# SBUF slot tags for the mixed rows and the output-projection weights, and the place where the second half's rows are split

A Trainium2 kernel in Tile, reviewed for correctness before it was run.

## The reference

~~~python
import jax, jax.numpy as jnp
from jax import lax
import numpy as np
D_MODEL = 1024
BATCH = 1
SEQ = 1024
DEPTH = 1
CHUNK = 64
LEFT_CHUNKS = 8
BAND = (LEFT_CHUNKS + 1) * CHUNK
ATT_HEAD_DIM = 64
ATT_HEADS = D_MODEL // 128
ATT_WIDTH = ATT_HEADS * ATT_HEAD_DIM
REL_CLIP = 128
CONV_CH = D_MODEL // 4
CONV_K = 3
SG_WIDTH = D_MODEL // 4
SG_GROUPS = 4
SG_GROUP_DIM = SG_WIDTH // SG_GROUPS
SG_BLOCK = 128
GROUP_DIM = 64
MIX_WIDTH = ATT_WIDTH + CONV_CH + SG_WIDTH
N_GROUPS = MIX_WIDTH // GROUP_DIM
IN_WIDTH = 3 * ATT_WIDTH + 3 * CONV_CH + 2 * SG_WIDTH
D_FF = 4 * D_MODEL
EPS = 1e-6
kernel_name = "hybrid_chunk_attn_gconv_gmlp_trunk"
def rms_norm(x, g):
    xf = x.astype(jnp.float32)
    y = xf * lax.rsqrt(jnp.mean(xf * xf, axis=-1, keepdims=True) + EPS)
    return (y * g.astype(jnp.float32)).astype(x.dtype)
def layer_norm(x, g, b):
    xf = x.astype(jnp.float32)
    mu = jnp.mean(xf, axis=-1, keepdims=True)
    var = jnp.mean(jnp.square(xf - mu), axis=-1, keepdims=True)
    y = (xf - mu) * lax.rsqrt(var + EPS)
    return (y * g.astype(jnp.float32) + b.astype(jnp.float32)).astype(x.dtype)
def chunked_rel_attention(q, k, v, rel_bias):
    b, s, h, dh = q.shape
    n_c = s // CHUNK
    qc = q.reshape(b, n_c, CHUNK, h, dh)
    pad = ((0, 0), (LEFT_CHUNKS, 0), (0, 0), (0, 0), (0, 0))
    kp = jnp.pad(k.reshape(b, n_c, CHUNK, h, dh), pad)
    vp = jnp.pad(v.reshape(b, n_c, CHUNK, h, dh), pad)
    kb = jnp.stack([kp[:, j:j + n_c] for j in range(LEFT_CHUNKS + 1)], axis=2).reshape(b, n_c, BAND, h, dh)
    vb = jnp.stack([vp[:, j:j + n_c] for j in range(LEFT_CHUNKS + 1)], axis=2).reshape(b, n_c, BAND, h, dh)
    rel = jnp.arange(CHUNK)[:, None] + LEFT_CHUNKS * CHUNK - jnp.arange(BAND)[None, :]
    idx = jnp.clip(rel, -REL_CLIP, REL_CLIP) + REL_CLIP
    bias = rel_bias.astype(jnp.float32)[:, idx]
    key_chunk = jnp.arange(n_c)[:, None] - LEFT_CHUNKS + jnp.arange(BAND)[None, :] // CHUNK
    valid = key_chunk >= 0
    scores = jnp.einsum('bnqhd,bnkhd->bnhqk', qc, kb).astype(jnp.float32) * (dh ** -0.5)
    scores = scores + bias[None, None]
    scores = jnp.where(valid[None, :, None, None, :], scores, jnp.float32(-1e30))
    p = jax.nn.softmax(scores, axis=-1).astype(v.dtype)
    out = jnp.einsum('bnhqk,bnkhd->bnqhd', p, vb)
    return out.reshape(b, s, h * dh)
def gated_short_conv(bg, cg, xh, conv_w):
    z = cg * xh
    s = z.shape[1]
    zp = jnp.pad(z, ((0, 0), (CONV_K - 1, 0), (0, 0)))
    y = sum(zp[:, j:j + s] * conv_w[j] for j in range(CONV_K))
    return bg * y
def spatial_gating(u, v, ln_g, ln_b, sg_w, sg_b):
    b, s, _ = u.shape
    u = jax.nn.gelu(u, approximate=False)
    v = layer_norm(jax.nn.gelu(v, approximate=False), ln_g, ln_b)
    vb = v.reshape(b, s // SG_BLOCK, SG_BLOCK, SG_GROUPS, SG_GROUP_DIM)
    mask = jnp.tril(jnp.ones((SG_BLOCK, SG_BLOCK), dtype=sg_w.dtype))
    ws = sg_w * mask[None]
    mixed = jnp.einsum('gts,bnsgc->bntgc', ws, vb) + sg_b.T[None, None, :, :, None]
    return u * mixed.reshape(b, s, SG_WIDTH)
def setup_inputs(seed: int = 0) -> dict:
    key = jax.random.key(seed)
    ks = jax.random.split(key, 16)
    f32 = jnp.float32
    nrm = lambda k, shp, sc: jax.random.normal(k, shp, f32) * sc
    return {
        "x": nrm(ks[0], (BATCH, SEQ, D_MODEL), 1.0),
        "mix_norm_g": 1.0 + nrm(ks[1], (DEPTH, D_MODEL), 0.02),
        "w_in": nrm(ks[2], (DEPTH, D_MODEL, IN_WIDTH), D_MODEL ** -0.5),
        "rel_bias": nrm(ks[3], (DEPTH, ATT_HEADS, 2 * REL_CLIP + 1), 0.1),
        "conv_w": nrm(ks[4], (DEPTH, CONV_K, CONV_CH), CONV_K ** -0.5),
        "sg_ln_g": 1.0 + nrm(ks[5], (DEPTH, SG_WIDTH), 0.02),
        "sg_ln_b": nrm(ks[6], (DEPTH, SG_WIDTH), 0.02),
        "sg_w": nrm(ks[7], (DEPTH, SG_GROUPS, SG_BLOCK, SG_BLOCK), 0.5 * SG_BLOCK ** -0.5),
        "sg_b": 1.0 + nrm(ks[8], (DEPTH, SG_GROUPS, SG_BLOCK), 0.02),
        "group_norm_g": 1.0 + nrm(ks[9], (DEPTH, MIX_WIDTH), 0.02),
        "w_out": nrm(ks[10], (DEPTH, MIX_WIDTH, D_MODEL), 0.5 * MIX_WIDTH ** -0.5),
        "mlp_norm_g": 1.0 + nrm(ks[11], (DEPTH, D_MODEL), 0.02),
        "w_up": nrm(ks[12], (DEPTH, D_MODEL, D_FF), D_MODEL ** -0.5),
        "w_down": nrm(ks[13], (DEPTH, D_FF, D_MODEL), 0.5 * D_FF ** -0.5),
        "final_norm_g": 1.0 + nrm(ks[14], (D_MODEL,), 0.02),
    }
def reference(x, mix_norm_g, w_in, rel_bias, conv_w, sg_ln_g, sg_ln_b, sg_w, sg_b,
              group_norm_g, w_out, mlp_norm_g, w_up, w_down, final_norm_g):
    b, s, _ = x.shape
    cuts = np.cumsum([ATT_WIDTH, ATT_WIDTH, ATT_WIDTH, CONV_CH, CONV_CH, CONV_CH, SG_WIDTH])
    for l in range(DEPTH):
        n = rms_norm(x, mix_norm_g[l])
        proj = jnp.einsum('bsd,de->bse', n, w_in[l])
        q, k, v, bg, cg, xh, su, sv = jnp.split(proj, cuts, axis=-1)
        shp = (b, s, ATT_HEADS, ATT_HEAD_DIM)
        y_a = chunked_rel_attention(q.reshape(shp), k.reshape(shp), v.reshape(shp), rel_bias[l])
        y_b = gated_short_conv(bg, cg, xh, conv_w[l])
        y_c = spatial_gating(su, sv, sg_ln_g[l], sg_ln_b[l], sg_w[l], sg_b[l])
        mixed = jnp.concatenate([y_a, y_b, y_c], axis=-1)
        g = group_norm_g[l].reshape(N_GROUPS, GROUP_DIM)
        mixed = rms_norm(mixed.reshape(b, s, N_GROUPS, GROUP_DIM), g).reshape(b, s, MIX_WIDTH)
        x = x + jnp.einsum('bse,ed->bsd', mixed, w_out[l])
        hdn = jnp.einsum('bsd,df->bsf', rms_norm(x, mlp_norm_g[l]), w_up[l])
        hdn = jnp.square(jax.nn.relu(hdn))
        x = x + jnp.einsum('bsf,fd->bsd', hdn, w_down[l])
    return rms_norm(x, final_norm_g)
_first_inputs = setup_inputs
def setup_inputs(seed=0):
    import zlib
    import numpy as np
    out = dict(_first_inputs(seed))
    spreads = {}
    factors = {'mix_norm_g': 3.411,
     'sg_ln_g': 8.0,
     'sg_ln_b': 8.0,
     'sg_b': 8.0,
     'group_norm_g': 6.056,
     'mlp_norm_g': 5.096,
     'final_norm_g': 2.876}
    for name, (base, spread) in spreads.items():
        noise = np.random.default_rng([zlib.crc32(name.encode()), seed]).standard_normal(out[name].shape)
        drawn = base * np.exp(spread * noise) if base else spread * noise
        out[name] = __import__('jax').numpy.asarray(drawn.astype(out[name].dtype))
    for name, factor in factors.items():
        out[name] = (out[name] * factor).astype(out[name].dtype)
    return out
_narrow_inputs = setup_inputs
def setup_inputs(seed=0):
    out = dict(_narrow_inputs(seed))
    wider = {'sg_ln_g': 12.0, 'sg_ln_b': 12.0, 'sg_b': 12.0, 'final_norm_g': 3.25}
    for name, times in wider.items():
        mean = out[name].mean()
        out[name] = (mean + times * (out[name] - mean)).astype(out[name].dtype)
    return out
_drawn_inputs = setup_inputs
def setup_inputs(seed=0):
    import zlib
    import numpy as np
    out = dict(_drawn_inputs(seed))
    spreads = {}
    factors = {}
    for name, (base, spread) in spreads.items():
        noise = np.random.default_rng([zlib.crc32(name.encode()), seed]).standard_normal(out[name].shape)
        drawn = base * np.exp(spread * noise) if base else spread * noise
        out[name] = __import__('jax').numpy.asarray(drawn.astype(out[name].dtype))
    for name, factor in factors.items():
        out[name] = (out[name] * factor).astype(out[name].dtype)
    return out
~~~

## The kernel before

This version deadlocked:

~~~text
DeadlockException: Deadlock detected!
Tile woh7_4328 (needed by I-4330, InstActivation from kernel.py::43) is waiting for a slot of tag 'VY' of pool 'L' (bufs=10); all of that tag's slots are held by woh1_4316, woh6_4322, wol1_4317, wol6_4323, ya0_1407, ya1_2101, ya2_2818, ya3_3512, yb0_3793, yb1_4160.
Tile o012_4476 (needed by I-4484, InstMatmult from kernel.py::57) is waiting for a slot of tag 'b' of pool 'psB' (bufs=6); all of that tag's slots are held by o000_4358, o001_4359, o002_4360, o003_4361, o010_4474, o011_4475.
Tile xr00_4459 (needed by I-4460, InstDMACopy from kernel.py::571) is waiting for a slot of tag 'wr' of pool 'W' (bufs=3); all of that tag's slots are held by gmlp_4356, wr_o2_4332, wr_o7_4326.
If the tiles on a line above must be live at the same time, raise bufs= for their tag or give some of them another tag.
  line 668, in kernel: with tile.TileContext(nc) as tc:
~~~

~~~python
from contextlib import ExitStack
import concourse.bass as bass
import concourse.tile as tile
from concourse import mybir
from concourse._compat import with_exitstack
from concourse.masks import make_identity
F32 = mybir.dt.float32
F32R = mybir.dt.float32r
AF = mybir.ActivationFunctionType
ALU = mybir.AluOpType
AX = mybir.AxisListType
PSUM = bass.MemoryType.PSUM
P = 128
T = 1024
D = 1024
NT = T // P
NK = D // P
HD = 64
NH = 8
CLIP = 128
EPS = 1e-6
NEG = -1e30
HALF = 512
C_V, C_BG, C_CG, C_XH, C_SU = 1024, 1536, 1792, 2048, 2304
NF = 4096 // P
TUNE = {"rate": [[0] * 16, [0] * 16, [0] * 16, [2] * 16], "a": 1, "pool": 0, "defer": 1, "drain": 1}
@with_exitstack
def trunk(ctx, tc, x, mix_g, w_in, rb_rev, conv_w, sg_ln_g, sg_ln_b, sg_w, sg_b,
          gn_g, w_out, mlp_g, w_up, w_down, fin_g, out):
    nc = tc.nc
    V, A, G, PE = nc.vector, nc.scalar, nc.gpsimd, nc.tensor
    load = nc.sync.dma_start
    const = ctx.enter_context(tc.tile_pool(name="const", bufs=1))
    W = ctx.enter_context(tc.tile_pool(name="W", bufs=2))
    L = ctx.enter_context(tc.tile_pool(name="L", bufs=1))
    sm = ctx.enter_context(tc.tile_pool(name="sm", bufs=8))
    SLOTS = {"N": 16, "QK": 6, "QC": 2, "VY": 10}
    def big(tag, shape, dt, name):
        return L.tile(shape, dt, tag=tag, bufs=SLOTS[tag], name=name)
    def raw_tile(shape, name):
        return W.tile(shape, F32, tag="wr", bufs=3, name=name)
    def split(raw, hi, lo):
        A.activation(hi, raw, AF.Copy)
        V.tensor_tensor(lo, raw, hi.bitcast(F32), op=ALU.subtract)
    def split_bg(raw, hi, lo):
        A.activation(hi, raw, AF.Copy)
        (G if TUNE["pool"] else V).tensor_tensor(lo, raw, hi.bitcast(F32), op=ALU.subtract)
    def load_w(src, name, raw=None, split=split):
        if raw is None:
            raw = raw_tile([P, NK, P], f"wr_{name}")
        load(raw, src.rearrange("(k p) m -> p k m", p=P))
        hi = W.tile([P, NK, P], F32R, tag="wh", name=f"wh_{name}")
        lo = W.tile([P, NK, P], F32R, tag="wl", name=f"wl_{name}")
        split(raw, hi, lo)
        return hi, lo
    def mm3(ps, sh, sl, mh, ml, start, stop):
        PE.matmul(ps, lhsT=sh, rhs=mh, start=start, stop=False)
        PE.matmul(ps, lhsT=sh, rhs=ml, start=False, stop=False)
        PE.matmul(ps, lhsT=sl, rhs=mh, start=False, stop=stop)
    ident = const.tile([P, P], F32, name="ident")
    make_identity(nc, ident)
    eps_t = const.tile([P, 1], F32, name="eps_t")
    G.memset(eps_t, EPS)
    mhalf = const.tile([P, 16], F32, name="mhalf")
    G.memset(mhalf, -0.5)
    cols = const.tile([P, 20], F32, name="cols")
    gneg = const.tile([P, 8], F32, name="gneg")
    ones = const.tile([P, P], F32R, name="ones")
    dram = ctx.enter_context(tc.tile_pool(name="dram", bufs=1, space=bass.MemoryType.DRAM))
    toep = dram.tile([NH, P, 384], F32, name="toep")
    def rstd_of(ss, n, scale):
        ms = sm.tile([P, 16], F32, tag="ms", name="ms")
        V.tensor_scalar(ms[:, :n], ss, scale, EPS, op0=ALU.mult, op1=ALU.add)
        r = sm.tile([P, 16], F32, tag="rs", name="rs")
        G.tensor_tensor(r[:, :n], ms[:, :n], mhalf[:, :n], op=ALU.pow)
        return r[:, :n]
    def rms_rows(src, g_bc, dst):
        ss = sm.tile([P, 1], F32, tag="ss", name="ss")
        A.activation(dst, src, AF.Square, accum_out=ss)
        r = rstd_of(ss, 1, 1.0 / D)
        V.scalar_tensor_tensor(dst, src, r, g_bc, op0=ALU.mult, op1=ALU.mult)
    class Rows:
        def __init__(self, name, tags):
            self.name = name
            self.tags = tags
            self.h = {}
            self.l = {}
        def alloc(self, hf, kp):
            if (hf, kp) not in self.h:
                tag = self.tags(hf, kp)
                self.h[hf, kp] = big(tag, [P, 2, HALF], F32R, f"{self.name}h{hf}{kp}")
                self.l[hf, kp] = big(tag, [P, 2, HALF], F32R, f"{self.name}l{hf}{kp}")
        def put(self, hf, kp, sl, ps):
            h, l = self.h[hf, kp], self.l[hf, kp]
            A.activation(h[:, :, sl], ps, AF.Copy)
            V.tensor_tensor(l[:, :, sl], ps, h.bitcast(F32)[:, :, sl], op=ALU.subtract)
        def hi(self, hf, k):
            return self.h[hf, k // 2][:, k % 2, :]
        def lo(self, hf, k):
            return self.l[hf, k // 2][:, k % 2, :]
    mixed = Rows("mx", lambda hf, kp: "QK" if kp == 3 else "QC" if (hf, kp) == (0, 0) else "N")
    attn = ExitStack()
    AP_ = attn.enter_context(tc.tile_pool(name="att", bufs=2))
    psA = attn.enter_context(tc.tile_pool(name="psA", bufs=2, space=PSUM, reuse_waits="tile"))
    ring = {"tags": ["acc"], "i": 0}
    def acc_tile(name, tag=None):
        if tag is None:
            ring["i"] += 1
            tag = ring["tags"][ring["i"] % len(ring["tags"])]
        return psA.tile([P, 1024 if tag == "S" else HALF], F32, tag=tag, bufs=2,
                        name=name)[:, :HALF]
    def tmp(name, dt=F32, m=HALF):
        return AP_.tile([P, HALF], dt, tag="tmp", bufs=4, name=name)[:, :m]
    def wide(name):
        return psA.tile([P, 1024], F32, tag="S", bufs=2, name=name)
    n = Rows("n", lambda hf, kp: "N")
    v2 = {}
    gmix = big("VY", [P, D], F32, "gmix")
    def load_moving(c0, m, name, place):
        kk = 1024 // m
        out_ = []
        for j in range(NK // kk):
            raw = raw_tile([P, kk, m], f"wr_{name}{j}")
            load(raw, w_in[j * kk * P:(j + 1) * kk * P, c0:c0 + m].rearrange("(k p) m -> p k m", p=P))
            hi, lo = place(j, kk, m)
            split(raw, hi, lo)
            out_ += [(hi[:, i, :], lo[:, i, :]) for i in range(kk)]
        return out_
    def place_w(name):
        return lambda j, kk, m: (W.tile([P, kk, m], F32R, tag="wh", name=f"{name}h{j}"),
                                 W.tile([P, kk, m], F32R, tag="wl", name=f"{name}l{j}"))
    def place_v(j, kk, m):
        if j == 3:
            return place_w("wv")(j, kk, m)
        return [big("QK", [P, kk, m], F32R, f"wv{a}{j}") for a in "hl"]
    def token_proj(t, ws, m, name):
        hf, sl = t // 4, slice((t % 4) * P, (t % 4 + 1) * P)
        ps = acc_tile(name)[:, :m]
        for k in range(NK):
            mm3(ps, n.hi(hf, k)[:, sl], n.lo(hf, k)[:, sl], ws[k][0], ws[k][1],
                k == 0, k == NK - 1)
        return ps
    ring["tags"] = ["acc", "PT", "acc"]
    vf = []
    for t in range(NT):
        hf, sl = t // 4, slice((t % 4) * P, (t % 4 + 1) * P)
        for kp in range(4):
            n.alloc(hf, kp)
        xt = raw_tile([P, D], f"x{t}")
        load(xt, x[t * P:(t + 1) * P, :])
        if t == 0:
            load(gmix, mix_g.partition_broadcast(P))
        xn = big("VY", [P, D], F32, f"xn{t}")
        rms_rows(xt, gmix, xn)
        ps = wide(f"xT{t}").rearrange("p (k m) -> p k m", k=NK)
        for k in range(NK):
            PE.transpose(ps[:, k, :], xn[:, k * P:(k + 1) * P], ident)
        for kp in range(4):
            n.put(hf, kp, sl, ps[:, 2 * kp:2 * kp + 2, :])
        if t == 0:
            wv = load_moving(C_V, 512, "wv", place_v)
            vf = [big("VY", [P, NT, P], F32, f"vf{p}") for p in range(4)]
        ps = token_proj(t, wv, 512, f"v{t}")
        for p in range(4):
            A.activation(vf[p][:, t, :], ps[:, p * P:(p + 1) * P], AF.Copy)
    def expand_v(p):
        v4 = vf[p].rearrange("p t (h e) -> p t h e", h=2)
        for hf in range(2):
            v2[p, hf] = big("VY", [P, 4, 2, P], F32R, f"v2{p}{hf}")
            for j in range(2):
                src = v4[:, 4 * hf:4 * hf + 4, j]
                dst = v2[p, hf][:, :, j]
                A.activation(dst[:, :, 0:HD], src, AF.Copy)
                V.tensor_tensor(dst[:, :, HD:P], src, dst.bitcast(F32)[:, :, 0:HD], op=ALU.subtract)
    rows = tmp("rows", m=P)
    load(rows[0:8, :], gn_g.rearrange("(c p) -> c p", p=P))
    load(rows[8:14, :], conv_w.rearrange("j (c p) -> (j c) p", p=P))
    load(rows[14:18, :], sg_b)
    ps = acc_tile("colsT")
    PE.transpose(ps[:, 0:18], rows[0:18, :], ident[0:18, 0:18])
    V.tensor_copy(cols[:, 0:18], ps[:, 0:18])
    V.tensor_scalar(gneg, ps[:, 0:8], -0.5, None, op0=ALU.mult)
    gcol = cols[:, 0:8]
    tmpc = tmp("tmpc", m=P)
    G.memset(tmpc, 0.0)
    G.memset(tmpc[0:64, 0:64], 1.0 / HD)
    G.memset(tmpc[64:128, 64:128], 1.0 / HD)
    V.tensor_copy(ones, tmpc)
    sel = tmp("sel8", m=P)
    G.memset(sel, 1.0)
    for j in range(2):
        v = sel[0:8, j * HD:(j + 1) * HD]
        G.affine_select(out=v, in_=v, pattern=[[0, HD]], compare_op=ALU.is_ge, fill=0.0,
                        base=-4 * j, channel_multiplier=1)
        G.affine_select(out=v, in_=v, pattern=[[0, HD]], compare_op=ALU.is_ge, fill=0.0,
                        base=4 * j + 3, channel_multiplier=-1)
    sel8 = AP_.tile([8, P], F32R, tag="sel8", bufs=1, name="sel8")
    V.tensor_copy(sel8, sel[0:8, :])
    mask8 = AP_.tile([8, 4], F32, tag="mask8", bufs=1, name="mask8")
    V.tensor_tensor(mask8, ident[0:8, 0:4], ident[0:8, 4:8], op=ALU.add)
    tmpd = tmp("tmpd", m=P)
    G.memset(tmpd, 0.0)
    G.memset(tmpd[0:1, 64:128], 1.0)
    crow = AP_.tile([P, P], F32R, tag="crow", bufs=1, name="crow")
    V.tensor_copy(crow, tmpd)
    tmpe = tmp("tmpe", m=64)
    G.memset(tmpe, NEG)
    cneg = AP_.tile([P, 64], F32R, tag="cneg", bufs=1, name="cneg")
    V.tensor_copy(cneg, tmpe)
    for h2 in range(4):
        rbt = raw_tile([P, 2, 257], f"rbt{h2}")
        load(rbt, rb_rev[2 * h2:2 * h2 + 2, :].partition_broadcast(P))
        vt = big("VY", [P, 2, 384], F32, f"vt{h2}")
        G.memset(vt, 0.0)
        for j in range(2):
            V.tensor_scalar(vt[:, j, 127:384], rbt[:, j, :], rbt[:, j, 0:1], None, op0=ALU.subtract)
        load(toep[2 * h2:2 * h2 + 2].rearrange("h p i -> p h i"), vt)
    def bias_tile(h):
        b = AP_.tile([P, 256], F32, tag="bias", name=f"bias{h}")
        flat = toep[h].rearrange("p i -> (p i)")
        load(b, flat[127:127 + P * 383].rearrange("(p i) -> p i", i=383)[:, 0:256])
        G.memset(b[0:64, 192:256], NEG)
        return b
    def chan_proj(hf, w, name):
        ps = acc_tile(name)
        for k in range(NK):
            mm3(ps, w[0][:, k, :], w[1][:, k, :], n.hi(hf, k), n.lo(hf, k), k == 0, k == NK - 1)
            yield
        return ps
    fillq = []
    def fill(cnt):
        while cnt > 0 and fillq:
            try:
                next(fillq[0])
                cnt -= 1
            except StopIteration:
                fillq.pop(0)
    def drain():
        fill(1 << 30)
    def qk_proj(p, res):
        for nm, c0, sc in (("k", 512, 1.0), ("q", 0, 0.125)):
            c = big("QC", [P, T], F32, f"{nm}c{p}")
            w = load_w(w_in[:, c0 + p * P:c0 + (p + 1) * P], f"{nm}{p}",
                       raw=c.rearrange("p (k m) -> p k m", k=NK), split=split_bg if p else split)
            for hf in range(2):
                ps = yield from chan_proj(hf, w, f"{nm}{p}{hf}")
                A.activation(c[:, hf * HALF:(hf + 1) * HALF], ps, AF.Copy, scale=sc)
            res.append(c)
    def expand(p, j, kc, qc):
        a, b = slice(j * HD, (j + 1) * HD), slice((1 - j) * HD, (2 - j) * HD)
        kh = big("QK", [P, T], F32R, f"kh{p}{j}")
        kl = big("QK", [P, T], F32R, f"kl{p}{j}")
        q2 = big("QK", [P, T], F32R, f"q{p}{j}")
        A.activation(kh[a, :], kc[a, :], AF.Copy)
        load(kh.bitcast(F32)[b, :], kh.bitcast(F32)[a, :])
        V.tensor_tensor(kl[a, :], kc[a, :], kh.bitcast(F32)[a, :], op=ALU.subtract)
        load(kl.bitcast(F32)[b, :], kl.bitcast(F32)[a, :])
        A.activation(q2[a, :], qc[a, :], AF.Copy)
        V.tensor_tensor(q2[b, :], qc[a, :], q2.bitcast(F32)[a, :], op=ALU.subtract)
        return q2, kh, kl
    def group_norm(y, c, nm, lsum=None):
        ps = acc_tile(f"ms{nm}")
        if lsum is not None:
            l2 = sm.tile([P, 8], F32, tag="l2", bufs=2, name=f"l2{nm}")
            V.scalar_tensor_tensor(l2, lsum, EPS, lsum, op0=ALU.mult, op1=ALU.mult)
            pt = psA.tile([P, HALF], F32, tag="PT", bufs=2, name=f"lT{nm}")
            PE.transpose(pt[0:8, 0:P], l2, ident)
            l3 = tmp(f"l3{nm}")[0:8]
            V.tensor_tensor(l3.rearrange("p (a m) -> p a m", m=P),
                            pt[0:8, 0:P].unsqueeze(1).to_broadcast([8, 4, P]),
                            mask8.unsqueeze(2).to_broadcast([8, 4, P]), op=ALU.mult)
            lh, ll = tmp(f"lh{nm}", F32R)[0:8], tmp(f"ll{nm}", F32R)[0:8]
            split(l3, lh, ll)
            yield
            PE.matmul(ps, lhsT=sel8, rhs=lh, start=True, stop=False)
            PE.matmul(ps, lhsT=sel8, rhs=ll, start=False, stop=False)
        sqh = tmp(f"sqh{nm}", F32R)
        A.activation(sqh, y, AF.Square)
        sq = tmp(f"sq{nm}")
        A.activation(sq, y, AF.Square)
        sql = tmp(f"sql{nm}", F32R)
        V.tensor_tensor(sql, sq, sqh.bitcast(F32), op=ALU.subtract)
        yield
        PE.matmul(ps, lhsT=ones, rhs=sqh, start=lsum is None, stop=False)
        PE.matmul(ps, lhsT=ones, rhs=sql, start=False, stop=True)
        eps = EPS if lsum is None else 0.0
        y0 = tmp(f"y0{nm}")
        A.activation(y0, ps, AF.Ln, bias=eps_t if lsum is None else 0.0)
        A.activation(y0, y0, AF.Exp, scale=-0.5)
        yield
        a = tmp(f"ra{nm}")
        A.activation(a, y0, AF.Square)
        V.scalar_tensor_tensor(a, ps, eps, a, op0=ALU.add, op1=ALU.mult)
        V.scalar_tensor_tensor(a, a, -3.0, y0, op0=ALU.add, op1=ALU.mult)
        yield
        V.scalar_tensor_tensor(y, a, gneg[:, c:c + 1], y, op0=ALU.mult, op1=ALU.mult)
    ya = {}
    def attention(p, j, q2, kh, kl, rate, lsum):
        bias = bias_tile(2 * p + j)
        if j == 0:
            ya[p] = big("VY", [P, T], F32, f"ya{p}")
        y = ya[p]
        for hf in range(2):
            if j == 0:
                lsum[hf] = sm.tile([P, 8], F32, tag="lsum", bufs=4, name=f"lsum{p}{hf}")
            for tb in (4 * hf, 4 * hf + 2):
                pth = AP_.tile([P, 1280], F32R, tag="pth", bufs=2, name=f"pth{p}{tb}{j}")
                ptl = AP_.tile([P, 1280], F32R, tag="ptl", bufs=2, name=f"ptl{p}{tb}{j}")
                for t in (tb, tb + 1):
                    nm = f"{p}{j}{t}"
                    tq = t - tb
                    kb0 = max(0, t - 4)
                    nb = t - kb0 + 1
                    nfar = max(0, t - 1 - kb0)
                    lo = 512 - P * nfar
                    nlo = 512 if t else 640
                    qs = q2[:, t * P:(t + 1) * P]
                    s = wide(f"s{nm}")
                    if nfar:
                        ks = slice(kb0 * P, (t - 1) * P)
                        PE.matmul(s[:, lo:512], lhsT=qs, rhs=kh[:, ks], start=True, stop=False)
                        PE.matmul(s[:, lo:512], lhsT=qs, rhs=kl[:, ks], start=False, stop=(t < 4))
                        if t >= 4:
                            PE.matmul(s[:, lo:lo + 64], lhsT=crow, rhs=cneg, start=False, stop=True)
                    ks = slice((t - 1) * P if t else 0, (t + 1) * P)
                    PE.matmul(s[:, nlo:768], lhsT=qs, rhs=kh[:, ks], start=True, stop=False)
                    PE.matmul(s[:, nlo:768], lhsT=qs, rhs=kl[:, ks], start=False, stop=True)
                    u = j * 8 + t
                    fill(rate[u] - min(rate[u], TUNE["a"]))
                    st = sm.tile([P, 4], F32, tag="st", name=f"st{nm}")
                    V.tensor_tensor_reduce(out=s[:, nlo:768], in0=s[:, nlo:768], in1=bias[:, nlo - 512:256],
                                           op0=ALU.add, op1=ALU.max, scale=1.0, scalar=NEG, accum_out=st[:, 0:1])
                    if nfar:
                        V.tensor_reduce(st[:, 1:2], s[:, lo:512], axis=AX.X, op=ALU.max)
                        V.tensor_scalar(st[:, 2:3], st[:, 0:1], st[:, 1:2], -1.0, op0=ALU.max, op1=ALU.mult)
                    else:
                        lo = nlo
                        V.tensor_scalar(st[:, 2:3], st[:, 0:1], -1.0, None, op0=ALU.mult)
                    w = 768 - lo
                    pr = AP_.tile([P, 640], F32, tag="P", bufs=3, name=f"pr{nm}")
                    lc = 4 * j + t % 4
                    A.activation(pr[:, :w], s[:, lo:768], AF.Exp, bias=st[:, 2:3],
                                 accum_out=lsum[hf][:, lc:lc + 1])
                    for d0, d1 in ((0, min(nb, 4)), (4, nb)):
                        if d1 <= d0:
                            continue
                        pt = psA.tile([P, HALF], F32, tag="PT", bufs=2, name=f"pt{nm}{d0}")
                        for d in range(d0, d1):
                            b = nb - 1 - d
                            PE.transpose(pt[:, (d - d0) * P:(d - d0 + 1) * P], pr[:, b * P:(b + 1) * P], ident)
                        src = pt[:, 0:(d1 - d0) * P].rearrange("p (d m) -> p d m", m=P)
                        dh = pth.rearrange("p (d m) -> p d m", m=256)[:, d0:d1, tq * P:(tq + 1) * P]
                        dl = ptl.rearrange("p (d m) -> p d m", m=256)[:, d0:d1, tq * P:(tq + 1) * P]
                        A.activation(dh, src, AF.Copy)
                        V.tensor_tensor(dl, src, dh.bitcast(F32), op=ALU.subtract)
                    fill(min(rate[u], TUNE["a"]))
                av = acc_tile(f"av{p}{tb}{j}", "PT")
                kbs = [tb] + [kb for kb in range(max(0, tb - 4), tb)] + [tb + 1]
                for i, kb in enumerate(kbs):
                    d0 = max(0, tb - kb)
                    q0 = max(0, kb - tb)
                    off, cnt = d0 * 256 + q0 * P, min(2, 5 - d0) - q0
                    col = q0 * P
                    lhs = v2[p, kb // 4][:, kb % 4, j, :]
                    for ph, pt in ((0, pth), (1, ptl)):
                        if cnt == 2:
                            base = min(off, 512)
                            rhs = pt[:, base:base + 768].rearrange("p (i c) -> p i c", c=384)
                            rhs = rhs[:, :, off - base:off - base + P]
                        else:
                            rhs = pt[:, off:off + P].unsqueeze(1)
                        dst = av[:, col:col + cnt * P].rearrange("p (i c) -> p i c", c=P)
                        PE.matmul(dst, lhsT=lhs, rhs=rhs, start=(i == 0 and ph == 0),
                                  stop=(i == len(kbs) - 1 and ph == 1))
                ol = tmp(f"ol{p}{tb}{j}", m=256)[0:HD]
                A.activation(ol, av[HD:P, 0:256], AF.Copy)
                V.tensor_tensor(y[j * HD:(j + 1) * HD, tb * P:(tb + 2) * P], av[0:HD, 0:256], ol, op=ALU.add)
            if j == 1:
                gn = group_norm(y[:, hf * HALF:(hf + 1) * HALF], p, f"a{p}{hf}", lsum[hf])
                if TUNE["defer"] and p < 3:
                    fillq.append(gn)
                else:
                    list(gn)
    def split_mixed(c, hf, y):
        mixed.alloc(hf, c // 2)
        split(y, mixed.hi(hf, c), mixed.lo(hf, c))
    zs = {}
    def conv_c(cc):
        zs[cc] = raw_tile([P, T], f"z{cc}")
        w = load_w(w_in[:, C_CG + cc * P:C_CG + (cc + 1) * P], f"cg{cc}", split=split_bg)
        for hf in range(2):
            ps = yield from chan_proj(hf, w, f"cg{cc}{hf}")
            A.activation(zs[cc][:, hf * HALF:(hf + 1) * HALF], ps, AF.Copy)
    def conv_x(cc):
        z = zs[cc]
        w = load_w(w_in[:, C_XH + cc * P:C_XH + (cc + 1) * P], f"xh{cc}", split=split_bg)
        for hf in range(2):
            ps = yield from chan_proj(hf, w, f"xh{cc}{hf}")
            sl = slice(hf * HALF, (hf + 1) * HALF)
            V.tensor_tensor(z[:, sl], ps, z[:, sl], op=ALU.mult)
    def conv_g(cc):
        z = zs[cc]
        y = big("VY", [P, T], F32, f"yb{cc}")
        yb[cc] = y
        wj = [cols[:, 8 + 2 * j + cc:9 + 2 * j + cc] for j in range(3)]
        A.activation(y, z, AF.Copy, scale=wj[2])
        V.scalar_tensor_tensor(y[:, 1:T], z[:, 0:T - 1], wj[1], y[:, 1:T], op0=ALU.mult, op1=ALU.add)
        V.scalar_tensor_tensor(y[:, 2:T], z[:, 0:T - 2], wj[0], y[:, 2:T], op0=ALU.mult, op1=ALU.add)
        w = load_w(w_in[:, C_BG + cc * P:C_BG + (cc + 1) * P], f"bg{cc}", split=split_bg)
        for hf in range(2):
            ps = yield from chan_proj(hf, w, f"bg{cc}{hf}")
            sl = slice(hf * HALF, (hf + 1) * HALF)
            V.tensor_tensor(y[:, sl], ps, y[:, sl], op=ALU.mult)
            yield from group_norm(y[:, sl], 4 + cc, f"b{cc}{hf}")
    def sgu(u, between):
        sgw = raw_tile([P, 4, P], "sgw")
        load(sgw, sg_w.rearrange("g t s -> t g s"))
        ps = acc_tile("sgwT")
        for g in range(4):
            PE.transpose(ps[:, g * P:(g + 1) * P], sgw[:, g, :], ident)
        wsT = tmp("wsT").rearrange("p (g t) -> p g t", g=4)
        A.activation(wsT, ps.rearrange("p (g t) -> p g t", g=4), AF.Copy)
        G.affine_select(out=wsT, in_=wsT, pattern=[[0, 4], [1, P]], compare_op=ALU.is_ge,
                        fill=0.0, base=0, channel_multiplier=-1)
        wsh, wsl = [AP_.tile([P, 4, P], F32R, tag="P", bufs=3, name=f"wsT{a}") for a in "hl"]
        split(wsT, wsh, wsl)
        lnr = raw_tile([P, 2, 256], "lnr")
        load(lnr[:, 0, :], sg_ln_g.partition_broadcast(P))
        load(lnr[:, 1, :], sg_ln_b.partition_broadcast(P))
        ln = AP_.tile([P, 2, 256], F32, tag="P", bufs=3, name="ln")
        V.tensor_copy(ln, lnr)
        ws = load_moving(C_SU + 256, 256, "ws", lambda j, kk, m: [
            AP_.tile([P, 5, 256], F32R, tag=t_, bufs=2, name=f"ws{t_}{j}")[:, 0:kk] for t_ in ("pth", "ptl")])
        vh = [big("VY", [P, 2, NT, HD], F32R, f"vh{i}") for i in range(2)]
        vl = [big("VY", [P, 2, NT, HD], F32R, f"vl{i}") for i in range(2)]
        for t in range(NT):
            ps = token_proj(t, ws, 256, f"sv{t}")
            gv = tmp(f"gv{t}", m=256)
            A.activation(gv, ps, AF.Gelu)
            bs = sm.tile([P, 6], F32, tag="bs", name="bs")
            V.bn_stats(bs, gv)
            mv = sm.tile([P, 2], F32, tag="mv", name="mv")
            V.bn_aggr(mv, bs)
            r = rstd_of(mv[:, 1:2], 1, 1.0)
            V.tensor_scalar(gv, gv, mv[:, 0:1], r, op0=ALU.subtract, op1=ALU.mult)
            V.tensor_tensor(gv, gv, ln[:, 0], op=ALU.mult)
            V.tensor_tensor(gv, gv, ln[:, 1], op=ALU.add)
            g4 = gv.rearrange("p (i g e) -> p i g e", i=2, g=2)
            for i in range(2):
                split(g4[:, i], vh[i][:, :, t, :], vl[i][:, :, t, :])
        ws = load_moving(C_SU, 256, "wu", place_w("wu"))
        u += [big("VY", [P, 4, 256], F32, f"u{i}") for i in range(2)]
        for t in range(NT):
            ps = token_proj(t, ws, 256, f"su{t}")
            A.activation(u[t // 4][:, t % 4, :], ps, AF.Gelu)
        tc.keep_in_program_order(A.preload_act_table_set("natural_log_exp_and_others"))
        between()
        for g in range(4):
            ps = acc_tile(f"sg{g}")
            i, j = g // 2, g % 2
            mm3(ps, wsh[:, g, :], wsl[:, g, :], vh[i][:, j].rearrange("p a b -> p (a b)"),
                vl[i][:, j].rearrange("p a b -> p (a b)"), True, True)
            for hf in range(2):
                us = u[hf][:, :, g * HD:(g + 1) * HD]
                pv = ps[:, hf * 256:(hf + 1) * 256].rearrange("p (a b) -> p a b", b=HD)
                V.scalar_tensor_tensor(us, pv, cols[:, 14 + g:15 + g], us, op0=ALU.add, op1=ALU.mult)
    def sgu_stat(u, rs):
        for hf in range(2):
            u3 = u[hf].rearrange("p a (g e) -> p (a g) e", e=HD)
            ss = sm.tile([P, 16], F32, tag="ss16", name="ss16")
            for i in range(2):
                sq = tmp(f"sqc{hf}{i}").rearrange("p (a e) -> p a e", e=HD)
                A.activation(sq, u3[:, 8 * i:8 * i + 8], AF.Square)
                V.tensor_reduce(ss[:, 8 * i:8 * i + 8], sq, axis=AX.X, op=ALU.add)
                yield
            rs.append(rstd_of(ss, 16, 1.0 / HD))
    def sgu_norm(u, rs):
        for hf in range(2):
            u3 = u[hf].rearrange("p a (g e) -> p (a g) e", e=HD)
            V.tensor_tensor(u3, u3, rs[hf].unsqueeze(2).to_broadcast([P, 16, HD]), op=ALU.mult)
            yield
    def sgu_rows(u):
        for hf in range(2):
            mixed.alloc(hf, 3)
            for cc in range(2):
                ps = acc_tile(f"uT{hf}{cc}")
                for a in range(4):
                    PE.transpose(ps[:, a * P:(a + 1) * P], u[hf][:, a, cc * P:(cc + 1) * P], ident)
                c = 6 + cc
                A.activation(mixed.hi(hf, c), ps, AF.Copy, scale=gcol[:, c:c + 1])
                V.scalar_tensor_tensor(mixed.lo(hf, c), ps, gcol[:, c:c + 1], mixed.hi(hf, c).bitcast(F32),
                                       op0=ALU.mult, op1=ALU.subtract)
    ring["tags"] = ["acc", "S", "PT", "acc", "S"]
    qk = []
    fillq.append(qk_proj(0, qk))
    drain()
    u, heads = [], []
    def between():
        heads.extend(expand(0, j, *qk) for j in range(2))
        expand_v(0)
    sgu(u, between)
    ring["tags"] = ["acc"]
    yb = {}
    def prepare(p, got):
        qk = []
        yield from qk_proj(p, qk)
        got.append(expand(p, 0, *qk))
        yield
        got.append(expand(p, 1, *qk))
        expand_v(p)
        yield
    rs = []
    pieces = ((conv_c(0),), (sgu_stat(u, rs), conv_x(0), sgu_norm(u, rs)), (conv_c(1),), (conv_x(1), conv_g(0), conv_g(1)))
    for p in range(4):
        nxt = []
        if p < 3:
            fillq.append(prepare(p + 1, nxt))
        fillq.extend(pieces[p])
        lsum = {}
        for j in range(2):
            attention(p, j, *heads[j], TUNE["rate"][p], lsum)
        if p < 3 and TUNE["drain"]:
            drain()
        while p < 3 and len(nxt) < 2:
            fill(1)
        heads = nxt
    def split_half(hf, ps):
        for p in ps:
            y = ya[p] if p < 4 else yb[p - 4]
            split_mixed(p, hf, y[:, hf * HALF:(hf + 1) * HALF])
    ring["tags"] = ["acc", "S", "PT", "S", "acc"]
    split_half(0, (0, 1))
    drain()
    sgu_rows(u)
    split_half(0, (2, 3, 4, 5))
    attn.close()
    M = ctx.enter_context(tc.tile_pool(name="mlp", bufs=2, reuse_waits="tile"))
    psB = ctx.enter_context(tc.tile_pool(name="psB", bufs=6, space=PSUM, reuse_waits="tile"))
    def bank(name):
        return psB.tile([P, HALF], F32, tag="b", name=name)
    corder = [0, 1, 6, 7, 2, 3, 4, 5]
    wo = {}
    for c in corder:
        raw = raw_tile([P, D], f"wr_o{c}")
        load(raw, w_out[c * P:(c + 1) * P, :])
        tag = "QK" if c == 0 else "VY" if c in (1, 2, 6, 7) else "N"
        hi = big(tag, [P, D], F32R, f"woh{c}")
        lo = big(tag, [P, D], F32R, f"wol{c}")
        split(raw, hi, lo)
        wo[c] = (hi, lo)
    h = {}
    n2 = Rows("m", lambda hf, kp: "N" if kp > 1 else "QC" if (hf, kp) == (0, 0) else "QK")
    gmlp = raw_tile([P, D], "gmlp")
    load(gmlp, mlp_g.partition_broadcast(P))
    for hf in range(2):
        if hf:
            split_half(1, range(6))
        for ch in range(2):
            cs = slice(ch * HALF, (ch + 1) * HALF)
            ps = [bank(f"o{hf}{ch}{a}") for a in range(4)]
            for i, c in enumerate(corder):
                for a in range(4):
                    sl = slice(a * P, (a + 1) * P)
                    mm3(ps[a], mixed.hi(hf, c)[:, sl], mixed.lo(hf, c)[:, sl],
                        wo[c][0][:, cs], wo[c][1][:, cs], i == 0, i == NK - 1)
            for a in range(4):
                t = 4 * hf + a
                if ch == 0:
                    h[t] = M.tile([P, D], F32, tag="H", bufs=8, name=f"h{t}")
                xr = raw_tile([P, HALF], f"xr{t}{ch}")
                load(xr, x[t * P:(t + 1) * P, cs])
                V.tensor_tensor(h[t][:, cs], ps[a], xr, op=ALU.add)
        for kp in range(4):
            n2.alloc(hf, kp)
        for a in range(4):
            t = 4 * hf + a
            sl = slice(a * P, (a + 1) * P)
            xn = big("VY", [P, D], F32, f"xn2{t}")
            rms_rows(h[t], gmlp, xn)
            for kq in range(2):
                ps = psB.tile([P, HALF], F32, tag="t", bufs=2, name=f"hT{t}{kq}").rearrange("p (k m) -> p k m", k=4)
                for k in range(4):
                    PE.transpose(ps[:, k, :], xn[:, (kq * 4 + k) * P:(kq * 4 + k + 1) * P], ident)
                for kp in range(2):
                    n2.put(hf, kq * 2 + kp, sl, ps[:, 2 * kp:2 * kp + 2, :])
    hid = {}
    def up(f):
        w = load_w(w_up[:, f * P:(f + 1) * P], f"u{f}")
        hh = big("N", [P, T], F32R, f"hh{f}")
        hl = big("N", [P, T], F32R, f"hl{f}")
        hid[f] = (hh, hl)
        for hf in range(2):
            sl = slice(hf * HALF, (hf + 1) * HALF)
            ps = bank(f"u{f}{hf}")
            for k in range(NK):
                mm3(ps, w[0][:, k, :], w[1][:, k, :], n2.hi(hf, k), n2.lo(hf, k), k == 0, k == NK - 1)
            r = M.tile([P, HALF], F32, tag="relu", name=f"r{f}{hf}")
            A.activation(r, ps, AF.Relu)
            A.activation(hh[:, sl], r, AF.Square)
            A.activation(r, r, AF.Square)
            V.tensor_tensor(hl[:, sl], r, hh.bitcast(F32)[:, sl], op=ALU.subtract)
    def load_down(f):
        raw = raw_tile([P, D], f"wr_d{f}")
        load(raw, w_down[f * P:(f + 1) * P, :])
        hi = big("VY", [P, D], F32R, f"wdh{f}")
        lo = big("VY", [P, D], F32R, f"wdl{f}")
        split(raw, hi, lo)
        return hi, lo
    def down_mm(ps, f, t, wd, cs, start, stop):
        sl = slice(t * P, (t + 1) * P)
        mm3(ps, hid[f][0][:, sl], hid[f][1][:, sl], wd[0][:, cs], wd[1][:, cs], start, stop)
    def down(fs, last):
        wd = {f: load_down(f) for f in fs}
        if not last:
            for hf in range(2):
                for ch in range(2):
                    cs = slice(ch * HALF, (ch + 1) * HALF)
                    ps = [bank(f"d{fs[0]}{hf}{ch}{a}") for a in range(4)]
                    for f in fs:
                        for a in range(4):
                            down_mm(ps[a], f, 4 * hf + a, wd[f], cs, f == fs[0], f == fs[-1])
                    for a in range(4):
                        t = 4 * hf + a
                        V.tensor_tensor(h[t][:, cs], ps[a], h[t][:, cs], op=ALU.add)
            return
        gfin = raw_tile([P, D], "gfin")
        load(gfin, fin_g.partition_broadcast(P))
        for t in range(NT):
            for ch in range(2):
                cs = slice(ch * HALF, (ch + 1) * HALF)
                ps = bank(f"d{fs[0]}{t}{ch}")
                for f in fs:
                    down_mm(ps, f, t, wd[f], cs, f == fs[0], f == fs[-1])
                V.tensor_tensor(h[t][:, cs], ps, h[t][:, cs], op=ALU.add)
            o = big("VY", [P, D], F32, f"o{t}")
            rms_rows(h[t], gfin, o)
            load(out[t * P:(t + 1) * P, :], o)
    FB = 2
    nbk = NF // FB
    for f in range(FB):
        up(f)
    for b in range(nbk):
        fs = [b * FB + i for i in range(FB)]
        if b + 1 < nbk:
            up((b + 1) * FB)
        down(fs, b == nbk - 1)
        if b + 1 < nbk:
            for i in range(1, FB):
                up((b + 1) * FB + i)
_INS = ["x", "mix_norm_g", "w_in", "rel_bias", "conv_w", "sg_ln_g", "sg_ln_b", "sg_w", "sg_b",
        "group_norm_g", "w_out", "mlp_norm_g", "w_up", "w_down", "final_norm_g"]
def kernel(**inputs):
    import numpy as np
    import concourse.bacc as bacc
    from concourse.bass_utils import run_bass_kernel_spmd
    nc = bacc.Bacc("TRN2", target_bir_lowering=False, num_devices=1)
    arrays, args = {}, []
    for name in _INS:
        a = np.asarray(inputs[name])
        if name != "final_norm_g":
            a = a[0]
        if name == "rel_bias":
            a = a[:, ::-1]
        a = np.ascontiguousarray(a)
        arrays[f"in_{name}"] = a
        args.append(nc.dram_tensor(f"in_{name}", a.shape, mybir.dt.from_np(a.dtype), kind="ExternalInput").ap())
    args.append(nc.dram_tensor("out_y", (T, D), F32, kind="ExternalOutput").ap())
    with tile.TileContext(nc) as tc:
        trunk(tc, *args)
    r = run_bass_kernel_spmd(nc, [arrays], core_ids=[0])
    return np.asarray(r.results[0]["out_y"]).reshape(1, T, D)
~~~

## The change

The change redistributes the 4 KiB tiles of pool `L` around the output projection. The second token half of `mixed`, kp 3 apart, takes its slots from tag `VY`, where the attention and conv rows it is made from already live, and three more `w_out` chunks move to tag `N`, freed by the first norm's rows, which makes six of the eight there. The second half is split during the first half's projection, at the column half that `TUNE["sp"]` selects, so the `ya`/`yb` slots are handed on early and the splits overlap matmuls.

~~~diff
--- before.py
+++ after.py
@@ -22,9 +22,9 @@
 NEG = -1e30
 HALF = 512
 C_V, C_BG, C_CG, C_XH, C_SU = 1024, 1536, 1792, 2048, 2304
 NF = 4096 // P
-TUNE = {"rate": [[0] * 16, [0] * 16, [0] * 16, [2] * 16], "a": 1, "pool": 0, "defer": 1, "drain": 1}
+TUNE = {"sp": 1, "rate": [[0] * 16, [0] * 16, [0] * 16, [2] * 16], "a": 1, "pool": 0, "defer": 1, "drain": 1}
 @with_exitstack
 def trunk(ctx, tc, x, mix_g, w_in, rb_rev, conv_w, sg_ln_g, sg_ln_b, sg_w, sg_b,
           gn_g, w_out, mlp_g, w_up, w_down, fin_g, out):
     nc = tc.nc
@@ -97,9 +97,9 @@
         def hi(self, hf, k):
             return self.h[hf, k // 2][:, k % 2, :]
         def lo(self, hf, k):
             return self.l[hf, k // 2][:, k % 2, :]
-    mixed = Rows("mx", lambda hf, kp: "QK" if kp == 3 else "QC" if (hf, kp) == (0, 0) else "N")
+    mixed = Rows("mx", lambda hf, kp: "QK" if kp == 3 else "QC" if (hf, kp) == (0, 0) else "VY" if hf else "N")
     attn = ExitStack()
     AP_ = attn.enter_context(tc.tile_pool(name="att", bufs=2))
     psA = attn.enter_context(tc.tile_pool(name="psA", bufs=2, space=PSUM, reuse_waits="tile"))
     ring = {"tags": ["acc"], "i": 0}
@@ -542,9 +542,9 @@
     wo = {}
     for c in corder:
         raw = raw_tile([P, D], f"wr_o{c}")
         load(raw, w_out[c * P:(c + 1) * P, :])
-        tag = "QK" if c == 0 else "VY" if c in (1, 2, 6, 7) else "N"
+        tag = "QK" if c == 0 else "VY" if c == 1 else "N"
         hi = big(tag, [P, D], F32R, f"woh{c}")
         lo = big(tag, [P, D], F32R, f"wol{c}")
         split(raw, hi, lo)
         wo[c] = (hi, lo)
@@ -552,11 +552,11 @@
     n2 = Rows("m", lambda hf, kp: "N" if kp > 1 else "QC" if (hf, kp) == (0, 0) else "QK")
     gmlp = raw_tile([P, D], "gmlp")
     load(gmlp, mlp_g.partition_broadcast(P))
     for hf in range(2):
-        if hf:
-            split_half(1, range(6))
         for ch in range(2):
+            if hf == 0 and ch == TUNE["sp"]:
+                split_half(1, range(6))
             cs = slice(ch * HALF, (ch + 1) * HALF)
             ps = [bank(f"o{hf}{ch}{a}") for a in range(4)]
             for i, c in enumerate(corder):
                 for a in range(4):
~~~

## The check

The check is the build for the chip, then a run in the instruction-level simulator with its race detector on. The run must end, and the outputs must be finite and agree with the reference within bounds. The ways it can end:

A. it passes
B. a data race: two accesses to the same memory (SBUF, PSUM or DRAM) that nothing orders, a PSUM bank conflict among them
C. a semaphore race: a wait that different increments can meet, or an increment or clear that is not ordered with a wait and can change what the wait sees
D. deadlock or hang: instructions wait on each other for ever, whether the build finds the cycle, the simulator stops, or the run times out
E. NaN or inf turns up in an output or on the way
F. wrong values: finite, but they differ from the reference by more than the check allows
G. a read of memory that was never written or still holds another tile's data, or an access out of bounds
H. the build refuses the kernel: no space, an operand or instruction that the hardware rules do not allow, or a check of the builder such as low-precision accumulation
I. the chip stops the program with an error

## The review, before the run

The old build stopped on slots, so those come first. Sizes are `SLOTS = {"N": 16, "QK": 6, "QC": 2, "VY": 10}`; every tile involved is 4 KiB, so retagging changes no slot size.

**VY (10), least slack.**
- During `attention(3, ...)` it holds `ya0`–`ya3`, `yb0`, `yb1`, `u0`, `u1` and two `v2` tiles: exactly 10. The old deadlock report shows that scheduling already got past this point.
- `v2` ends with the last `av` matmuls and `u` with `sgu_rows(u)`. That leaves 6 held, and `woh1`/`wol1` make 8.
- `split_half(1, range(6))` then first-writes hi and lo of kp 0: 10 held.
- Splitting c=0 and c=1 is the last read of `ya0` and `ya1`, because `split_half(0, (0, 1))` came earlier. Both slots go to kp 1.
- Splitting c=2 and c=3 frees `ya2` and `ya3` for kp 2. Splitting c=4 and c=5 frees `yb0` and `yb1`.
- At rest there are 6 mixed tiles and 2 weight tiles, so 2 slots remain for `xn2{t}`. Each `xn2` tile is released by its own transposes.
- Each wait points to an earlier instruction that needs nothing later. The two slots of a kp pair come from two different finished tiles, so hi cannot starve lo.

**N (16).** `n` used all 16 and ends with the last `chan_proj`, inside `drain()`. Then `mixed` (0,1) and (0,2) take 4 and `w_out` chunks 2–7 take 12: exactly 16. `n2` (0,2) and (0,3) take the 4 mixed slots after both `ch` passes of half 0. `n2` (1,2) and (1,3) follow the freed weights. Eight slots remain for `hid`, enough for four pairs.

**QK (6) and QC (2).** QK holds `mixed` kp 3 for both halves (4) plus `woh0`/`wol0` (2). `n2` (0,1) follows `mixed` (0,3). `n2` (1,0) and (1,1) follow `mixed` (1,3) and chunk 0. QC passes from `mixed` (0,0) to `n2` (0,0) after half 0.

**wr (3).** The raw weight tiles now drain, because every `split` destination has a slot. `gmlp` then keeps one slot and the `xr` tiles rotate through two. Each `xr` ends at its own add into `h`.

**PSUM.** `psB` uses 6 `b` banks and 2 `t` banks, 8 in all. `o012` waits for `o000`, which needs only the first column half's matmuls and `xr00`. Neither depends on `split_half(1)`. Each accumulation group has its own bank, started at `i == 0` and stopped at `i == NK - 1`.

**Call count and order.** `if hf == 0 and ch == TUNE["sp"]:` with `sp` = 1 fires once, before any read of `mixed.hi(1, c)` for c below 6. Chunks 6 and 7 of that half are written in `sgu_rows`. The deferred norms are drained before this, and for p = 3 `list(gn)` runs at once, so the `ya` rows are final. Tile orders the in-place norm writes against the split reads.

**Space.** `L` 136 KiB, `W` 28, `att` about 39, `sm` and `const` about 4: roughly 207 of the 208 KiB usable in the Trainium skill's SBUF page. The change does not move it. `mlp` (36 KiB) fits where `att` was.

**Uninitialised reads.**
- The `pth`/`ptl` windows step by 384 and select only key distances already written; d0=3 reads 768 and 1152, inside 1280.
- The flat slice for the bias read ends at 49151 of 49152 elements.
- All `lsum` columns for both j are written before the norm.

**Numerics.**
- The three-product float32r matmuls are unchanged.
- `mean(y²) + EPS·l²` is the right norm for unnormalised attention rows.
- One Newton step follows the Ln/Exp seed.
- Subtracting the far bias is a per-head softmax shift.

**Engine rules.** No VectorE instruction takes two SBUF inputs that start in different quadrants. GpSimd touches no PSUM.

The place that deserves the least trust is the VY handover in `split_half(1, range(6))`: it runs at 10 of 10 and depends on the release of each `ya` row. The count closes.

Chances: A 83%, B 3%, C 1%, D 6%, E 1%, F 3%, G 1%, H 2%, I 0%.

Forecast: A

## The result

The version passed the check.

## Why

The build and the simulator run went through, so the slot counts decide. The earlier build shows what they had to cure.

**The old cycle, in code order.**
- The rows `ya0`–`ya3`, `yb0`, `yb1` are written first, then `woh1`/`wol1` and `woh6`/`wol6`: ten VY tiles.
- Next comes `woh7`, the waiter. The two `woh6`/`wol6` slots and the two of chunk 1 last through the projection.
- The rows end only at `split_half(1, range(6))`, which stood later, under `if hf:`.
- That call wrote `mixed` tiles of tag N. Its N slots sufficed by count: 4 for `mixed` half 0, 6 for chunks 3–5, 6 for half 1.
- However, tiles of one tag are first written in code order, and the N tiles of `n2` for half 0 came before them. Those need the half-0 projection, which needs chunk 7.
- So `woh7` waited for rows whose release stood behind `woh7`.

The other two lines of the report follow. `wr_o7` waits for `woh7`. `wr_o2` feeds a VY tile behind it, and `gmlp` holds the third raw slot, so `xr00` gets none. The six banks `o000`–`o003`, `o010`, `o011` cannot finish, so `o012` gets none.

**VY now.** `"VY" if c == 1 else "N"` leaves two weight tiles. Six rows, two weights and the first `mixed` pair of half 1 make 10. Half 0 of each row was read earlier by `split_half(0, ...)`, so each split in half 1 is its row's last read. Chunks 0 and 1 free two slots for the second pair, chunks 2 and 3 two for the third, and chunks 4 and 5 two for `xn2`. No step needs the projection.

Keeping chunks 6 and 7 in VY beside the new `mixed` tag would make 12 before the first split. `woh7` would then stand before the `mixed` tiles whose splits free the rows: a cycle again (not run).

**N now.** Four `mixed` tiles and twelve weight tiles are exactly 16. The next N tiles in code order, `n2` of half 0, wait for the four `mixed` tiles, which end with the half-0 matmuls. Nothing in that projection needs a further N slot.

**wr and PSUM.** Every raw weight tile has a destination, so its slot frees. `gmlp` keeps one slot and `xr` turns over in two. Each add into `h` frees a bank for the next group.

**The moved call.** `if hf == 0 and ch == TUNE["sp"]:` fires once with `sp` = 1. With `sp` = 2 it would never fire, and `mixed.hi(1, 0)` would fail on a missing key at build (not run). The call uses only `split` on tiles of `L`, so closing `attn` before it is harmless. The rows are final: the fillers were drained, and for p = 3 `list(gn)` ran in place.

**Values.** Tags and position change no arithmetic. Tile orders the in-place write `V.scalar_tensor_tensor(y, a, gneg[:, c:c + 1], y, ...)` before the split that reads `y`.

**Not settled.** No run separates the parts of the change. By the counts, moving the call alone with the old tags, or changing the tags alone with the old position, might also have built. The gain in overlap and the error margin are not shown.

## On a chip

The Trainium skill's ScalarE page gives measured table errors on the chip, up to 165 ULP for exp. Nothing shown says how closely the simulator follows those tables or the chip's float32r rounding, so the numerical margin on a chip is open.

## The review in hindsight

The forecast was right. The deciding step was following VY through `split_half(1, range(6))` trip by trip: 10 held, then two rows ended for each pair of `mixed` tiles, with no link back to the projection. The exact count of 16 in N and the remark that the raw tiles drain "because every `split` destination has a slot" closed the other two lines of the old report.

One real gap remains. The review counts slots but never explains the old cycle. There the N count was enough, 4 + 6 + 6 = 16, and the first-write order within the tag closed the loop: `n2` of half 0 stood before `mixed` of half 1. The same order check on the new tags was only implicit, in "Each wait points to an earlier instruction that needs nothing later". Spelled out, it is that `mixed` of half 1 now precedes every `xn2` tile in VY and that the next tiles after the weights in N are those of `n2`, with `hid` later. The 6% for D could then have been lower.

## What to carry to other kernels

When tiles move between slot tags, list each tag's tiles in the order of their first write, and for each one that must wait name the last read that frees its slot. A sufficient count is not enough: an earlier tile of the same tag that waits for later work blocks every tile behind it. In a deadlock report with several lines, look for the one wait that explains the others, here a weight tile that kept raw slots and PSUM banks occupied.
